# A change to a kernel

A Trainium2 kernel in raw Bass. Each change is traced through the code before it is run; then its result is given, and at the end why.

## The inputs

From the reference program:

~~~python
D_MODEL = 1024
BATCH = 1
SEQ = 512
DEPTH = 2
GRID_W = 64
CTX_LEN = 256
N_MIXERS = 2
RMS_EPS = 1e-6
RW_HEAD = 64
RW_WIDTH = D_MODEL
RW_HEADS = RW_WIDTH // RW_HEAD
W_LORA = 64
A_LORA = 64
RW_IN_COLS = 4 * RW_WIDTH + 2 * (W_LORA + A_LORA)
RW_MIX_COLS = 3 * RW_WIDTH + 2 * (W_LORA + A_LORA)
GN_EPS = 64e-5
DA_HEADS = 8
DA_HEAD = 64
DA_VHEAD = 2 * DA_HEAD
DA_QW = DA_HEADS * 2 * DA_HEAD
DA_VW = DA_HEADS * DA_VHEAD
DA_GW = DA_VW
DA_IN_COLS = 2 * DA_QW + DA_VW + DA_GW
SUBLN_EPS = 1e-5
ROPE_THETA = 10000.0
ROPE_FREQS = DA_HEAD // 4
Q_BLOCK = 128
N_A = (DEPTH + 1) // 2
N_B = DEPTH // 2
HEAD_DIM = 64
N_HEADS_MOBA = 6
N_HEADS_DIL = 6
N_HEADS_MEM = 4
D_MOBA = N_HEADS_MOBA * HEAD_DIM
D_DIL = N_HEADS_DIL * HEAD_DIM
D_MEM = N_HEADS_MEM * HEAD_DIM
D_MIX = D_MOBA + D_DIL + D_MEM
D_IN = 4 * D_MOBA + 4 * D_DIL + 2 * D_MEM
N_MEM = 256
MOBA_BLOCK = 256
MOBA_TOPK = 3
MOBA_Q_CHUNK = 32
DIL_PATTERNS = ((128, 1), (512, 4), (2048, 16))
EPS = 1e-6
def setup_inputs(seed=0):
    out = dict(first_inputs(seed))
    for name, value in second_inputs(seed + 1).items():
        if name != "x":
            out[name + "_2"] = value
    return out
def setup_inputs(seed=0):
    import zlib
    import numpy as np
    out = dict(_drawn_inputs(seed))
    spreads = {}
    factors = {'norm_g': 6.221,
     'rw_w2': 8.0,
     'rw_a0': 7.242,
     'rw_a2': 7.408,
     'rw_gn_g': 45.395,
     'rw_gn_b': 42.481,
     'da_qn': 8.0,
     'da_kn': 8.0,
     'da_lam': 8.0,
     'da_subln': 64.0,
     'mem_2': 2.775,
     'norm_g_2': 8.0,
     'mem_norm_g_2': 25.204,
     'qk_g_2': 8.0}
    for name, (base, spread) in spreads.items():
        noise = np.random.default_rng([zlib.crc32(name.encode()), seed]).standard_normal(out[name].shape)
        drawn = base * np.exp(spread * noise) if base else spread * noise
        out[name] = jnp.asarray(drawn.astype(out[name].dtype))
    for name, factor in factors.items():
        out[name] = (out[name] * factor).astype(out[name].dtype)
    return out
~~~

## The kernel

This version passes the check below. Parts that the changes do not touch are left out, as marked.

~~~python
from contextlib import ExitStack
import math
import numpy as np
import concourse.bass as bass
from concourse import mybir
ALU = mybir.AluOpType
ACT = mybir.ActivationFunctionType
F32 = mybir.dt.float32
F32R = mybir.dt.float32r
AX = mybir.AxisListType
NCTX, NLAT, NT = 256, 512, 768
NEG = -1.0e30
DECAY = math.exp(-0.5)
LAM_INIT = 0.8 - 0.6 * math.exp(-0.3)
NSLOT = 4
PCOLS = {}
_n = 0
for _name, _w in (("cs", 16), ("ada_b", 48), ("norm_g", 16), ("mu", 26), ("kk", 8), ("ka", 8), ("rk", 8),
                  ("gn_g", 8), ("gn_b", 8), ("a0", 16), ("qn", 1), ("kn", 1), ("subln", 1), ("ng2", 16),
                  ("mng2", 16), ("qkg", 12), ("lam", 256)):
    PCOLS[_name] = (_n, _w)
    _n += _w
NPAR = _n
CCOLS = {}
# ... lines 25 to 28 left out
NCON = _n
RCOLS = {"tri": (0, 512), "msk": (512, 512), "lvl": (1024, 2 * 6 * 128)}
NRC = 1024 + 1536
ACOLS = {"rot1": (0, 128), "rot2": (128, 128), "cos1": (256, 768), "sin1": (1024, 768)}
NAC = 1792
BCOLS = {"rot2": (0, 128), "cos2": (128, 512), "sin2": (640, 512), "mw1": (1152, 512), "mw2": (1664, 512)}
NBC = 2176
# ... lines 36 to 89 left out
class Prog:
    def __init__(self, nc, ctx):
        self.nc, self.ctx = nc, ctx
        self.q = {e: [] for e in ("pe", "act", "dve", "pool", "sp")}
        self.sem = {e: ctx.enter_context(nc.semaphore("s_" + e)) for e in self.q}
        self.n = {e: 0 for e in self.q}
        self.seen = {e: {} for e in self.q}
        self.slots = {}
    def wait(self, e, *toks):
        for t in toks:
            if t is None:
                continue
            if isinstance(t, list):
                self.wait(e, *t)
                continue
            s, v = t
            if self.seen[e].get(id(s), 0) < v:
                self.seen[e][id(s)] = v
                self.q[e].append(lambda eng, s=s, v=v: eng.wait_ge(s, v))
    def op(self, e, fn, *toks):
        self.wait(e, *toks)
        self.n[e] += 1
        s = self.sem[e]
        self.q[e].append(lambda eng: fn(eng).then_inc(s, 1))
        return (s, self.n[e])
    def quiet(self, e, fn, *toks):
        self.wait(e, *toks)
        self.q[e].append(fn)
    def dma(self, slot, dst, src, *toks, e="sp"):
        self.wait(e, *toks)
        if slot not in self.slots:
            self.slots[slot] = [self.ctx.enter_context(self.nc.semaphore("d_" + slot)), 0]
        r = self.slots[slot]
        r[1] += 16
        self.q[e].append(lambda eng, s=r[0]: eng.dma_start(dst, src).then_inc(s, 16))
        return (r[0], r[1])
    def last(self, e):
        return (self.sem[e], self.n[e]) if self.n[e] else None
    def play(self, e, eng):
        for f in self.q[e]:
            f(eng)
def build(nc, T):
    with ExitStack() as ctx:
        P = Prog(nc, ctx)
        body(nc, ctx, P, T)
        block = ctx.enter_context(nc.Block())
        @block.sync
        def _(e):
            P.play("sp", e)
        @block.gpsimd
        def _(e):
            P.play("pool", e)
        @block.scalar
        def _(e):
            P.play("act", e)
        @block.vector
        def _(e):
            P.play("dve", e)
        @block.tensor
        def _(e):
            P.play("pe", e)
def body(nc, ctx, P, T):
    def sb(c, name, cols):
        return c.enter_context(nc.sbuf_tensor(name, [128] + list(cols), F32))
    def pe(fn, *t):
        return P.op("pe", fn, *t)
    tables = [""]
    def act(out, in_, f, *t, scale=1.0, bias=0.0, accum=None):
        want = {ACT.Exp: "el", ACT.Ln: "el", ACT.Silu: "silu", ACT.Sigmoid: "sig", ACT.Tanh: "tanh"}.get(f)
        if want and want != tables[0]:
            tables[0] = want
            if want == "el":
                P.quiet("act", lambda e: e.preload_act_table_set("natural_log_exp_and_others"))
        if accum is None:
            return P.op("act", lambda e: e.activation(out, in_, f, bias=bias, scale=scale), *t)
        return P.op("act", lambda e: e.activation(out, in_, f, bias=bias, scale=scale, accum_out=accum), *t)
    def copy(e, out, in_, *t):
        if e == "act":
            return P.op("act", lambda g: g.activation(out, in_, ACT.Copy), *t)
        return P.op(e, lambda g: g.tensor_copy(out, in_), *t)
    def tt(e, out, a, b, o, *t):
        return P.op(e, lambda g: g.tensor_tensor(out, a, b, o), *t)
    def ts(e, out, a, s1, s2, o0, o1, *t):
        if o1 is None:
            return P.op(e, lambda g: g.tensor_scalar(out, a, s1, None, o0), *t)
        return P.op(e, lambda g: g.tensor_scalar(out, a, s1, s2, o0, o1), *t)
    def stt(out, a, s, b, o0, o1, *t):
        return P.op("dve", lambda g: g.scalar_tensor_tensor(out=out, in0=a, scalar=s, in1=b, op0=o0, op1=o1), *t)
    psum = ctx.enter_context(nc.psum_tensor("ps", [128, 8, 512], F32))
    bank_free = Banks()
    bank, bank2 = bank_free.take, bank_free.take2
    def mms(lst, *toks, skip=False):
        P.wait("pe", *toks)
        for k, (o, l, r, st, sp_) in enumerate(lst):
            f = lambda e, o=o, l=l, r=r, st=st, sp_=sp_: e.matmul(o, l, r, start=st, stop=sp_, skip_group_check=skip)
            if k == len(lst) - 1:
                return P.op("pe", f)
            P.quiet("pe", f)
    con = sb(ctx, "con", [NCON])
    par = sb(ctx, "par", [NPAR])
    t_con = P.dma("con", con[:, :], T["con"])
    t_par = P.dma("par", par[:, :], T["par"])
    P.t_in = [t_con, t_par]
    def C(name, a=0, n=None):
        o, w = CCOLS[name]
        return con[:, o + a:o + (w if n is None else a + n)]
    def Q(name, a=0, n=None):
        o, w = PCOLS[name]
        return par[:, o + a:o + (w if n is None else a + n)]
    ident, ones, blk = C("ident"), C("ones"), C("blk")
    EPS = {v: C("eps", k, 1) for k, v in enumerate((1e-6, 1e-5, 64e-5, 1e-12))}
    def transposes(lst, *toks):
        P.wait("pe", *toks)
        for k, (o, i) in enumerate(lst):
            f = lambda e, o=o, i=i: e.transpose(o, i, ident)
            if k == len(lst) - 1:
                return P.op("pe", f)
            P.quiet("pe", f)
    class Ring:
        now = None
        def __init__(self, c, name, n):
            self.buf, self.name, self.n, self.k = sb(c, name, [n, 8, 128]), name, n, 0
            self.free = [[P.last(e) for e in ("pe", "act", "dve", "pool")]] * n
            Ring.now = self
        def load(self, src):
            i = self.k % self.n
            self.k += 1
            return i, P.dma(f"{self.name}{i}", self.buf[:, i, :, :], src, self.free[i])
    sm = sb(ctx, "sm", [160])
    modcs = sb(ctx, "modc", [2, 24, 2])
# ... lines 220 to 222 left out
    def modulation(layer, done):
        modc, AB = modcs[:, layer], ABs[:, layer]
        R = Ring.now
        i = bank()
        P.wait("pe", bank_free[i], t_cs, t_con)
        for m in range(24):
            w, tw = R.load(T["ada"][layer, m])
# ... lines 230 to 235 left out
        bank_free[i] = [t1]
# ... lines 237 to 239 left out
    def rstd(src_sq, widths, R, lhs, eps, n, t_sq, *free, N=None):
        out = []
        for (a, b) in widths:
# ... lines 243 to 247 left out
            M = (src_sq[0] if N is None else N)[:, a:b]
            t3 = ts("dve", M, psum[:, i, 0:b - a], 0.5 / n, 0.5 * eps, ALU.mult, ALU.add, t1)
            bank_free[i] = [t3]
            t4 = tt("pool", M, M, R[:, a:b], ALU.mult, t2, t3)
            t5 = tt("pool", M, M, R[:, a:b], ALU.mult, t4)
            out.append(P.op("dve", lambda e, M=M, r=R[:, a:b]: e.scalar_tensor_tensor(
                out=r, in0=M, scalar=1.5, in1=r, op0=ALU.subtract, op1=ALU.mult, reverse0=True), t5))
        return out
    def spans(W):
        return [(0, 256), (256, 768)] if W == 768 else ([(0, 512)] if W == 512 else [(0, 256)])
    def normed(c, xT, W, hT, A, B, t_x, t_ab, tag, streams, *free):
        R = sb(c, "R" + tag, [W])
# ... lines 260 to 264 left out
        for k in range(8):
            for a, b, s in streams:
                t = stt(hT[:, k, a:b], xT[:, k, a:b], A(k, s), R[:, a:b], ALU.mult, ALU.mult, tr, t_ab, t_pe)
                if B is not None:
                    t = act(hT[:, k, a:b], hT[:, k, a:b], ACT.Identity, t, bias=B(k, s))
            last.append(t)
        return last
    def proj_cm(wsrc, hT, W, t_h, K=8):
        R = Ring.now
        w, tw = R.load(wsrc)
        res = []
        t = None
        for a, b in spans(W):
            i = bank()
            t = mms([(psum[:, i, 0:b - a], R.buf[:, w, k, :], hT[:, k, a:b], k == 0, k == K - 1) for k in range(K)],
                    tw, t_h, bank_free[i])
            res.append((i, a, b))
        R.free[w] = t
        return res, t
    def proj_tm(wsrc, hT, W, t_h, dst, e, *free):
        R = Ring.now
# ... lines 286 to 288 left out
        for n0 in range(0, W // 128, 4):
            n1 = min(W // 128, n0 + 4)
            i = bank()
            P.wait("pe", bank_free[i])
            for n in range(n0, n1):
                t = mms([(psum[:, i, 128 * (n - n0):128 * (n - n0) + 128], hT[:, k, 128 * n:128 * n + 128],
                          R.buf[:, w, k, :], k == 0, k == 7) for k in range(8)], tw, t_h)
            tc = copy(e, dst[:, n0:n1, :], psum[:, i, 0:128 * (n1 - n0)].rearrange("p (n c) -> p n c", c=128), t, *free)
            bank_free[i] = [tc]
            outs.append(tc)
        R.free[w] = t
        return outs
    def barrier():
        toks = [P.last(e) for e in ("pe", "act", "dve", "pool")]
        for e in P.q:
            P.wait(e, *toks)
    kit = Kit()
    kit.sb = sb
    kit.act = act
    kit.copy = copy
    kit.tt = tt
    kit.ts = ts
    kit.stt = stt
    kit.mms = mms
    kit.psum = psum
    kit.bank = bank
    kit.bank2 = bank2
    kit.bank_free = bank_free
# ... lines 317 to 339 left out
class Banks:
    def __init__(self):
        self.free = [[] for _ in range(8)]
        self.order = list(range(8))
    def __getitem__(self, i):
        return self.free[i]
    def __setitem__(self, i, toks):
        self.free[i] = toks
        self.order.append(i)
    def take(self):
        return self.order.pop(0)
    def take2(self):
        for i in self.order:
            j = i ^ 1
            if j in self.order:
                self.order.remove(i)
                self.order.remove(j)
                return min(i, j)
        raise RuntimeError("no two banks side by side")
def pace(*gens):
    left = [[0, n, g] for g, n in gens]
    while left:
        x = min(left, key=lambda x: (x[0] + 1) / x[1])
        x[0] += 1
        try:
            next(x[2])
        except StopIteration:
            left.remove(x)
def weave(*gens):
    gens = list(gens)
    while gens:
        for g in list(gens):
            try:
                next(g)
            except StopIteration:
                gens.remove(g)
class Kit:
    pass
def time_mix(nc, P, T, g_):
    sb, act, copy, tt, ts, stt, mms, psum = g_.sb, g_.act, g_.copy, g_.tt, g_.ts, g_.stt, g_.mms, g_.psum
    bank, bank_free, C, Q = g_.bank, g_.bank_free, g_.C, g_.Q
    ident, blk, modc, AB = g_.ident, g_.blk, g_.modcs[:, 0], g_.ABs[:, 0]
    transposes, rstd, spans, proj_cm, barrier = g_.transposes, g_.rstd, g_.spans, g_.proj_cm, g_.barrier
    t_con, t_par = g_.t_con, g_.t_par
    A = lambda k, s: AB[:, k, s:s + 1]
    B = lambda k, s: modc[:, k, s:s + 1]
# ... lines 386 to 389 left out
    xT = sb(cx, "xT0", [8, NT])
    t_x = P.dma("x", xT[:, :, :], T["x"], e="act")
    mods = {}
    weave(g_.modulation(0, mods))
# ... lines 394 to 398 left out
    w0b = sb(c, "w0b", [2, 1024])
    t_w2 = P.dma("lw2", lw2[:, :, :], T["lw2"])
    t_w0 = P.dma("w0b", w0b[:, :, :], T["w0b"])
    tl = sb(c, "tl", [NT])
    la = sb(c, "la", [NT])
# ... lines 404 to 407 left out
    kb = [sb(c, f"km{i}", [NT]) for i in range(2)]
    gbuf = [sb(c, f"gbuf{i}", [2, NT]) for i in range(2)]
    sqb = [sb(c, f"sqb{i}", [2, NT]) for i in range(1)] * 2
    sgb = [sb(c, f"sgb{i}", [1024]) for i in range(1)] * 2
    t_mu1 = ts("dve", omu[:, 0, :], Q("mu"), -1.0, 1.0, ALU.mult, ALU.add, t_par)
    t_mu2 = ts("dve", omu[:, 1, :], Q("mu"), 0.5, None, ALU.mult, None)
    t_zero = None
    for i in range(2):
        for cc in (0, 257, 770):
            t_zero = P.op("pool", lambda e, i=i, cc=cc: e.memset(pads[i][:, cc:cc + 1], 0.0))
    nmix = [0]
    padfree = [None, None]
    def mix(wsrc, mucol, dst, *free):
# ... lines 421 to 424 left out
        for (b, a, e_) in res:
            o = 1 if a == 0 else 2
            tp = copy("act", pad[:, a + o:e_ + o], psum[:, b, 0:e_ - a], t, t_zero, padfree[i])
            bank_free[b] = [tp]
        t1 = tt("dve", ss[:, 0:769], pad[:, 0:769], pad[:, 2:771], ALU.add, tp)
# ... lines 430 to 439 left out
    t_la = mix(T["rw_in"][33], 25, la)
    stored = []
    sfree = [None, None]
    sgfree = [None, None]
    M_ = {}
    def project(gp):
        u = gp % 2
        f = sfree[u]
        X = M_[gp] = {}
        X["k"] = mix(T["rw_in"][8 + gp], 8 + gp, kb[u], f)
        yield
        X["r"] = mix(T["rw_in"][gp], gp, s7[u][:, 2, :], f)
        yield
        X["v"] = mix(T["rw_in"][16 + gp], 16 + gp, s7[u][:, 4, :], f)
        yield
        res, t = proj_cm(T["rw_in"][24 + gp], hT, NT, t_h)
        for (i, a, b) in res:
            t = act(gbuf[u][:, 0, a:b], psum[:, i, 0:b - a], ACT.Silu, t, f)
            bank_free[i] = [t]
        X["g"] = t
        yield
    def post(gp):
        u = gp % 2
        X = M_[gp]
        S7, k = s7[u], kb[u]
        sq, rr = sqb[u][:, 0, :], sqb[u][:, 1, :]
        col = Q("kk", gp, 1)
        t = ts("dve", S7[:, 3, :], k[:, :], col, None, ALU.mult, None, X["k"], sfree[u])
        tq = act(sq, S7[:, 3, :], ACT.Square, t, P.last("dve"), P.last("pool"))
        yield
        t = rstd([sq], spans(NT), rr, blk, 1e-12, 1.0, tq)
        t_kk = tt("dve", S7[:, 3, :], S7[:, 3, :], rr, ALU.mult, t)
        yield
        tb = {}
        for d in range(2):
            bd, kd = S7[:, 0 if d == 0 else 5, :], S7[:, 1 if d == 0 else 6, :]
            for a, b in spans(NT):
                i = bank()
                t = mms([(psum[:, i, 0:b - a], lw2[:, 2 + d, 128 * gp:128 * gp + 128], la[:, a:b], True, True)],
                        t_w2, t_la, bank_free[i])
                ta = act(bd[:, a:b], psum[:, i, 0:b - a], ACT.Sigmoid, t, sfree[u], bias=Q("a0", 8 * d + gp, 1))
                bank_free[i] = [ta]
            t = ts("dve", kd, bd, -1.0, Q("ka", gp, 1), ALU.add, ALU.mult, ta)
            t_kd = stt(kd, kd, 1.0, k[:, :], ALU.add, ALU.mult, t, X["k"])
            tb[d] = (t_kd, stt(bd, bd, -1.0, S7[:, 3, :], ALU.mult, ALU.mult, ta, t_kk))
        yield
        bon = sq
        t = tt("dve", bon, S7[:, 1, :], S7[:, 6, :], ALU.add, tb[0][0], tb[1][0])
        t = stt(bon, bon, Q("rk", gp, 1), S7[:, 2, :], ALU.mult, ALU.mult, t, X["r"])
        for a, b in spans(NT):
            i = bank()
            t1 = mms([(psum[:, i, 0:b - a], blk, bon[:, a:b], True, True)], t, bank_free[i])
            t1 = tt("dve", gbuf[u][:, 1, a:b], psum[:, i, 0:b - a], S7[:, 4, a:b], ALU.mult, t1, X["v"], sfree[u])
            bank_free[i] = [t1]
        w = [tb[0], tb[1]]
        w = [tb[0][1], tb[1][1], t1, X["g"], X["v"], X["r"]]
        td = []
        for n in range(6):
            td.append(P.dma(f"st{n}", T["str"][gp, n], S7[:, :, 128 * n:128 * n + 128], *w))
        td.append(P.dma("sbg", T["bg"][gp], gbuf[u][:, :, :], *w))
        sfree[u] = td + [t1, tb[0][1], tb[1][1]]
        stored.extend(td)
        yield
    nsg = [0]
    def decays():
        for d in range(2):
            for n in range(6):
                u = nsg[0] % 2
                nsg[0] += 1
                for z in range(2):
                    i = bank()
                    t = mms([(psum[:, i, :], tl[:, 128 * n:128 * n + 128], lw2[:, d, 512 * z:512 * z + 512],
                              True, True)], t_w2, t_tl, bank_free[i])
                    t = tt("dve", sgb[u][:, 512 * z:512 * z + 512], psum[:, i, :], w0b[:, d, 512 * z:512 * z + 512],
                           ALU.add, t, t_w0, sgfree[0])
                    bank_free[i] = [t]
                t = act(sgb[u][:, :], sgb[u][:, :], ACT.Sigmoid, t)
                t = P.dma("sgst", T["sg"][d, n], sgb[u][:, :], t)
                sgfree[0] = t
                stored.append(t)
                yield
    weave(project(0))
    dg = decays()
    mg = g_.modulation(1, mods)
    for gp in range(8):
        fill = [(dg, 12), (mg, 25)] if gp == 0 else []
        if gp < 7:
            pace((post(gp), 4), (project(gp + 1), 4), *fill)
        else:
            weave(post(gp))
    P.t_mod = mods[1]
    barrier()
    c.close()
    c = ExitStack()
    rc = sb(c, "rc", [NRC])
    t_rc = P.dma("rc", rc[:, :], T["rc"])
    TRI = lambda d: rc[:, 256 * d:256 * d + 256]
    MSK = lambda d: rc[:, 512 + 256 * d:512 + 256 * d + 256]
    LVL = lambda d, l: rc[:, 1024 + (6 * d + l) * 128:1024 + (6 * d + l + 1) * 128]
    NL = 3
    ld = sb(c, "ld", [NL, 2, 2, 5, 128])
    sgl = sb(c, "sgl", [NL, 2, 256])
    oTs = sb(c, "oT", [2, 2, NT])
    trs_ = sb(c, "tr", [2, 2, 1792])
    inv = c.enter_context(nc.sbuf_tensor("inv", [128, 2, 2048], F32R))
    idr = c.enter_context(nc.sbuf_tensor("idr", [128, 128], F32R))
    t_idr = copy("dve", idr[:, :], ident, t_con)
    S = sb(c, "S", [2, 2, 2, 128])
    keep = sb(c, "keep", [3, 2, 2560])
    pcs = sb(c, "pcs", [3, 2, 4])
    K2 = {}
    for z in range(3):
        for d in range(2):
            o = 0
            for nm, w in (("rho", 256), ("Lb", 512), ("Lk", 512), ("kt", 256), ("bt", 256), ("vt", 256),
                          ("W1", 256), ("W2", 256)):
                K2[z, nm, d] = keep[:, z, d, o:o + w]
                o += w
    Ut2 = sb(c, "Ut", [2, 2, 256])
    F_ = [0, 1, 2, 3, 4, 5]
    B_ = [1, 0, 5, 4, 3, 2]
    hl = [(j, p) for j in range(2) for p in range(2)]
    X2 = {}
    hs = lambda ap, h: ap[:, 128 * h:128 * h + 128]
    b2 = lambda ap: ap.rearrange("p (q t) -> p q t", q=2)
    v4 = lambda ap: ap.rearrange("p (h t) -> p h t", h=4)
# ... lines 566 to 571 left out
    def fetch(u):
        g, m = divmod(u, 6)
        tile = (F_[m], B_[m])
        w = u % NL
        X = X2[u] = {}
        for d in range(2):
            a = 0 if d == 0 else 2
            src = T["str"][2 * g:2 * g + 2, tile[d], :, a:a + 5, :].rearrange("q p n t -> p q n t")
            f = readers.get(u - NL)
            t1 = P.dma(f"ld{w}{d}", ld[:, w, d].rearrange("p q n t -> p q (n t)"),
                       src.rearrange("p q n t -> p q (n t)"), stored, f)
            t2 = P.dma(f"sl{w}{d}", sgl[:, w, d, :], T["sg"][d, tile[d], :, 256 * g:256 * g + 256], f)
            X[d] = {"t_ld": t1, "t_sg": t2}
    t_osp = []
    def prepare(u):
# ... lines 587 to 590 left out
        w = u % NL
        pw = [P.last("pe"), P.last("dve"), P.last("act"), P.last("pool")]
        for d in range(2):
            X = x[d]
            X["tok"] = slice(128 * tile[d], 128 * tile[d] + 128)
            tr = trs_[:, u % 2]
            L5 = lambda nm, d=d: ld[:, w, d, :, {"b": 0, "kd": 1, "r": 2, "kk": 3, "v": 4}[nm] if d == 0 else
                                    {"r": 0, "kk": 1, "v": 2, "b": 3, "kd": 4}[nm], :]
            t_ld, t_sg = X["t_ld"], X["t_sg"]
            K_ = {nm: K2[z, nm, d] for nm in ("rho", "Lb", "Lk", "kt", "bt", "vt", "W1", "W2")}
            Pinv = at = tr[:, d, 0:256]
            AR = tr[:, d, 256:768].rearrange("p (q s t) -> p q s t", q=2, s=2)
            be, ka = tr[:, d, 768:1024], tr[:, d, 1024:1280]
            LKs = tr[:, d, 768:1280]
            LA = tr[:, d, 1280:1792]
            i = bank()
            t = mms([(psum[:, i, 256 * p:256 * p + 256], sgl[:, w, d, 128 * p:128 * p + 128], TRI(d),
                      True, True) for p in range(2)], t_sg, t_rc, bank_free[i])
            cum = psum[:, i, :].rearrange("p (q s t) -> p q s t", q=2, s=2)
            t1 = act(AR[:, :, 1, :], cum[:, :, 0, :], ACT.Exp, t, *pw)
            t2 = act(b2(Pinv), cum[:, :, 0, :], ACT.Exp, scale=-1.0)
            t3 = act(AR[:, :, 0, :], cum[:, :, 1, :], ACT.Exp)
            bank_free[i] = [t3]
            e0 = 63 if d == 0 else 0
            tpc = copy("pool", pcs[:, z, d, :].rearrange("p (q c) -> p q c", q=2), AR[:, :, 1, e0:128:64], t1, *pw)
            ta2 = tt("dve", AR[:, :, 0, :], AR[:, :, 0, :], L5("kk"), ALU.mult, t3, t_ld)
            ta1 = tt("dve", AR[:, :, 1, :], AR[:, :, 1, :], L5("r"), ALU.mult, t1, tpc, t_ld)
            tb = tt("pool", b2(be), b2(Pinv), L5("b"), ALU.mult, t2, t_ld, *pw)
            tk_ = tt("dve", b2(ka), b2(Pinv), L5("kd"), ALU.mult, t2, t_ld)
            X["tro"] = copy("pool", b2(K_["rho"]), AR[:, :, 1, :], ta1)
            i = bank()
            t = transposes([(psum[:, i, 128 * p:128 * p + 128], b2(be)[:, p, :]) for p in range(2)] +
                           [(psum[:, i, 256 + 128 * p:384 + 128 * p], b2(ka)[:, p, :]) for p in range(2)],
                           tb, tk_, bank_free[i])
            t4 = copy("act", K_["bt"], psum[:, i, 0:256], t)
            t5 = copy("act", K_["kt"], psum[:, i, 256:512])
            bank_free[i] = [t5]
            i = bank()
            t = transposes([(psum[:, i, 128 * p:128 * p + 128], AR[:, p, 0, :]) for p in range(2)] +
                           [(psum[:, i, 256 + 128 * p:384 + 128 * p], L5("v")[:, p, :]) for p in range(2)],
                           ta2, t_ld, bank_free[i])
            readers.setdefault(u, []).extend([t, ta1, ta2, tb, tk_])
            t6 = copy("act", at, psum[:, i, 0:256], t, tk_, tb)
            t7 = copy("act", K_["vt"], psum[:, i, 256:512])
            bank_free[i] = [t7]
            X.update(t7=t7, t6=t6)
            yield
            msk = MSK(d).rearrange("p (s t) -> p s t", s=2)
            got = []
            for which, src in ((0, be), (1, ka)):
                for j in range(2):
                    i = bank()
                    t = mms([(psum[:, i, 256 * p:256 * p + 256], b2(src)[64 * j:64 * j + 64, p, :],
                              AR[64 * j:64 * j + 64, p, :, :], True, True) for p in range(2)],
                            ta1, ta2, bank_free[i])
                    got.append((which, j, i, t))
            for which, j, i, t in got:
                pv = psum[:, i, :].rearrange("p (q s t) -> p q s t", q=2, s=2)
# ... lines 649 to 652 left out
                t = tt("dve", strict, pv[:, :, 0, :], msk[:, 0, :].unsqueeze(1).to_broadcast([128, 2, 128]),
                       ALU.mult, t)
                t_L = tt("dve", incl, pv[:, :, 1, :], msk[:, 1, :].unsqueeze(1).to_broadcast([128, 2, 128]),
                         ALU.mult)
                bank_free[i] = [t_L]
                if which == 0:
                    t_LA = t_L
            yield
            i = bank()
            t = mms([(psum[:, i, 64 * (2 * p + j):64 * (2 * p + j) + 64], hs(LKs, 2 * j + p),
                      K_["vt"][:, 64 * (2 * p + j):64 * (2 * p + j) + 64], True, True) for j, p in hl],
                    t_L, t7, bank_free[i])
            X["t_y0"] = copy("act", K_["W2"], psum[:, i, 0:256], t)
            bank_free[i] = [X["t_y0"]]
            X.update(LA=LA, at=at, K=K_, tpc=tpc, t_LA=t_LA)
            yield
    def invert(u):
        x = X2[u]
        pw = [P.last("pe"), P.last("dve"), P.last("act"), P.last("pool")]
        for d in range(2):
            X = x[d]
            D, E, Y, NTb = (inv[:, d, 512 * w:512 * w + 512] for w in range(4))
            LA, t_LA = X["LA"], X["t_LA"]
            lv = lambda l, d=d: LVL(d, l).unsqueeze(1).to_broadcast([128, 4, 128])
            idb = ident.unsqueeze(1).to_broadcast([128, 4, 128])
            t = tt("dve", v4(E), v4(LA), lv(0), ALU.mult, t_LA, *pw)
            X["t_e"] = tt("dve", v4(E), v4(E).bitcast(F32), idb, ALU.add, t)
            i = bank()
            t = mms([(psum[:, i, 128 * h:128 * h + 128], hs(E, h), idr[:, :], True, True) for h in range(4)],
                    X["t_e"], t_idr, bank_free[i])
            X["t_d"] = copy("act", D, psum[:, i, :], t)
            bank_free[i] = [X["t_d"]]
            X["t_n"] = tt("pool", v4(NTb), v4(LA), lv(1), ALU.mult, t_LA, *pw)
            X.update(D=D, E=E, Y=Y, NTb=NTb, lv=lv)
        yield
        for l in range(1, 6):
            for d in range(2):
                X = x[d]
                i = bank()
                t = mms([(psum[:, i, 128 * h:128 * h + 128], hs(X["NTb"], h), hs(X["D"], h), True, True)
                         for h in range(4)], X["t_n"], X["t_d"], bank_free[i])
                X["ty"] = copy("act", X["Y"], psum[:, i, :], t)
                bank_free[i] = [X["ty"]]
                if l < 5:
                    X["t_n"] = tt("pool", v4(X["NTb"]), v4(X["LA"]), X["lv"](l + 1), ALU.mult, t)
            yield
            for d in range(2):
                X = x[d]
                i = bank()
                td = mms([(psum[:, i, 128 * h:128 * h + 128], hs(X["E"], h), hs(X["Y"], h), True, True)
                          for h in range(4)], X["ty"], X["t_e"], bank_free[i])
                if l < 5:
                    i2 = bank()
                    te = mms([(psum[:, i2, 128 * h:128 * h + 128], hs(X["Y"], h), hs(X["E"], h), True, True)
                              for h in range(4)], bank_free[i2])
                X["t_d"] = tt("dve", X["D"], X["D"].bitcast(F32), psum[:, i, :], ALU.add, td)
                bank_free[i] = [X["t_d"]]
                if l < 5:
                    X["t_e"] = tt("dve", X["E"], X["E"].bitcast(F32), psum[:, i2, :], ALU.add, te)
                    bank_free[i2] = [X["t_e"]]
            yield
        for d in range(2):
            X = x[d]
            i = bank()
            t = mms([(psum[:, i, 128 * h:128 * h + 128], hs(X["D"], h), idr[:, :], True, True)
                     for h in range(4)], X["t_d"], bank_free[i])
            X["t_e"] = copy("act", X["E"], psum[:, i, :], t)
            bank_free[i] = [X["t_e"]]
            i = bank()
            t = mms([(psum[:, i, 128 * h:128 * h + 128], hs(X["LA"], h), hs(X["D"], h).bitcast(F32), True, True)
                     for h in range(4)], bank_free[i])
            idb = ident.unsqueeze(1).to_broadcast([128, 4, 128])
            t1 = tt("pool", v4(X["D"]), idb, v4(X["D"]).bitcast(F32), ALU.subtract, t)
            X["ty"] = tt("dve", X["Y"], X["D"].bitcast(F32), psum[:, i, :], ALU.add, t1)
            bank_free[i] = [X["ty"]]
        yield
        for d in range(2):
            X = x[d]
            i = bank()
            t = mms([(psum[:, i, 128 * h:128 * h + 128], hs(X["Y"], h), hs(X["E"], h), True, True)
                     for h in range(4)], X["ty"], X["t_e"], bank_free[i])
            X["t_e"] = tt("dve", X["LA"], X["E"].bitcast(F32), psum[:, i, :], ALU.add, t)
            bank_free[i] = [X["t_e"]]
        yield
        for d in range(2):
            X = x[d]
            W1, W2 = X["K"]["W1"], X["K"]["W2"]
            i = bank()
            t = mms([(psum[:, i, 64 * (2 * p + j):64 * (2 * p + j) + 64], hs(X["LA"], 2 * j + p),
                      W2[:, 64 * (2 * p + j):64 * (2 * p + j) + 64], True, True) for j, p in hl],
                    X["t_e"], X["t_y0"], bank_free[i])
            X["t_w2"] = copy("act", W2, psum[:, i, 0:256], t)
            bank_free[i] = [X["t_w2"]]
            i = bank()
            t = mms([(psum[64 * j:64 * j + 64, i, 128 * p:128 * p + 128],
                      X["at"][:, 64 * (2 * p + j):64 * (2 * p + j) + 64], hs(X["LA"], 2 * j + p), True, True)
                     for j, p in hl], X["t6"], bank_free[i])
            X["t_w1"] = copy("act", W1, psum[:, i, 0:256], t)
            bank_free[i] = [X["t_w1"]]
    def chain(u):
# ... lines 753 to 760 left out
        K_ = {(nm, d): K2[z, nm, d] for nm in ("rho", "Lb", "Lk", "kt", "bt", "vt", "W1", "W2") for d in range(2)}
        Ut = Ut2[:, u % 2]
        for s in range(2):
            half = (s, 1 - s)
            iu = bank()
            P.wait("pe", bank_free[iu])
            for d in range(2):
                r0 = 64 * half[d]
                w1 = b2(K_["W1", d])
                t_u = mms([(psum[r0:r0 + 64, iu, 128 * p:128 * p + 128], w1[:, p, r0:r0 + 64],
                            S[:, d, s_cur[d], p, :], True, True) for p in range(2)], x[d]["t_w1"], t_s[d])
            for d in range(2):
                r0 = 64 * half[d]
# ... lines 774 to 776 left out
            for d in range(2):
                r0 = 64 * half[d]
                if s == 0:
                    x[d]["io"] = bank()
                    P.wait("pe", bank_free[x[d]["io"]])
                io = x[d]["io"]
                x[d]["t_os"] = mms([(psum[:, io, 256 * s + 64 * p:256 * s + 64 * p + 64], S[:, d, s_cur[d], p, :],
                                     b2(K_["rho", d])[:, p, r0:r0 + 64], True, True) for p in range(2)],
                                   x[d]["tro"])
            yield
            for d in range(2):
# ... lines 788 to 792 left out
                for p in range(2):
                    o_ = psum[:, i, 128 * p:128 * p + 128]
                    cs = slice(128 * p, 128 * p + 128)
                    lst += [(o_, K_["kt", d][r0:r0 + 64, cs], K_["vt", d][r0:r0 + 64, cs], True, False),
                            (o_, K_["bt", d][r0:r0 + 64, cs], Ut[r0:r0 + 64, d, cs], False, True)]
                ts_ = mms(lst, x[d]["t_u"], bank_free[i])
                pc = b2(pcs[:, z, d, :])[:, :, half[d]:half[d] + 1]
# ... lines 800 to 810 left out
        for d in range(2):
            X = x[d]
            i = bank()
            lst = []
            for j, p in hl:
                o_ = psum[64 * j:64 * j + 64, i, 128 * p:128 * p + 128]
                cs = slice(64 * (2 * p + j), 64 * (2 * p + j) + 64)
                lst += [(o_, K_["vt", d][:, cs], hs(K_["Lk", d], 2 * j + p), True, False),
                        (o_, Ut[:, d, cs], hs(K_["Lb", d], 2 * j + p), False, True)]
            t = mms(lst, X["t_u"], bank_free[i])
            first = (tile[d], d) in ((0, 0), (1, 1), (2, 0), (3, 0), (4, 1), (5, 1))
            od = oT[:, :, X["tok"]]
            src = psum[:, i, 0:256].rearrange("p (q t) -> p q t", q=2)
            if first:
                t1 = copy("act", od, src, t, ofree[g % 2])
            else:
                t1 = tt("dve", od, od, src, ALU.add, t, t_o[g])
            bank_free[i] = [t1]
            io = X["io"]
            for s in range(2):
                hf = s if d == 0 else 1 - s
                o2 = oT[:, :, 128 * tile[d] + 64 * hf:128 * tile[d] + 64 * hf + 64]
                t1 = tt("dve", o2, o2, psum[:, io, 256 * s:256 * s + 128].rearrange("p (q t) -> p q t", q=2),
                        ALU.add, t1, X["t_os"])
            bank_free[io] = [t1]
            t_o[g].append(t1)
            yield
        if m == 5:
            ofree[g % 2] = P.dma(f"os{g % 2}", T["o"][:, 2 * g:2 * g + 2, :], oT, t_o[g])
            t_osp.append(ofree[g % 2])
    fetch(0)
    fetch(1)
    weave(prepare(0))
    fetch(2)
    pace((invert(0), 14), (prepare(1), 6))
    for u in range(24):
        if u + 3 < 24:
            fetch(u + 3)
        parts = [(chain(u), 7)]
        if u + 1 < 24:
            parts.append((invert(u + 1), 14))
        if u + 2 < 24:
            parts.append((prepare(u + 2), 6))
        pace(*parts)
    barrier()
    for e in P.q:
        P.wait(e, t_osp)
    c.close()
    c = ExitStack()
    g_.Ring(c, "wo", 6)
    yT = sb(c, "yT", [8, NT])
    xT = sb(c, "xTb", [8, NT])
    t_xl = P.dma("xl", xT[:, :, :], T["x"], e="act")
    ol = [sb(c, f"ol{i}", [NT]) for i in range(4)]
    bgl = [sb(c, f"bgl{i}", [2, NT]) for i in range(4)]
    sq4 = [sb(c, f"sq4{i}", [2, NT]) for i in range(2)]
    t_y = []
    lfree = [None] * 4
    def readout(gp):
        u = gp % 4
        o, bg = yT[:, gp, :], bgl[u]
        to = P.dma(f"ol{u}", ol[u][:, :], T["o"][:, gp, :], lfree[u], e="act")
        tb = P.dma(f"bgl{u}", bg[:, :, :], T["bg"][gp], lfree[u], e="act")
        yield
        sq, rr = sq4[gp % 2][:, 0, :], sq4[gp % 2][:, 1, :]
        for a, b in spans(NT):
            i = bank()
            t = mms([(psum[:, i, 0:b - a], blk, ol[u][:, a:b], True, True)], to, bank_free[i])
            t = stt(o[:, a:b], psum[:, i, 0:b - a], -1.0 / 64, ol[u][:, a:b], ALU.mult, ALU.add, t)
            bank_free[i] = [t]
        yield
        tq = act(sq, o, ACT.Square, t, P.last("pool"), P.last("dve"))
        yield
        tr_ = rstd([sq], spans(NT), rr, blk, 64e-5, 64.0, tq)
        yield
        t = tt("dve", o, o, rr, ALU.mult, tr_)
        t = ts("dve", o, o, Q("gn_g", gp, 1), Q("gn_b", gp, 1), ALU.mult, ALU.add, t)
        t = tt("dve", o, o, bg[:, 1, :], ALU.add, tb, t)
        t = tt("dve", o, o, bg[:, 0, :], ALU.mult, t)
        lfree[u] = [t, P.last("pe")]
        t_y.append(t)
    weave(readout(0), readout(1))
    weave(readout(2), readout(3))
    weave(readout(4), readout(5))
    weave(readout(6), readout(7))
    for k in range(8):
        res, t = proj_cm(T["rw_out"][k], yT, NT, t_y)
        for (i, a, b) in res:
# ... lines 899 to 901 left out
            bank_free[i] = [tx]
    P.t_x1 = P.dma("xs", T["x1"], xT[:, :, :], tx)
    barrier()
    for e in P.q:
        P.wait(e, P.t_x1)
    c.close()
class Scratch:
    def __init__(self, sb, c, W, tag, n):
        self.sets = [(sb(c, f"sq{tag}{i}", [W]), sb(c, f"R{tag}{i}", [W]), sb(c, f"tm{tag}{i}", [512])) for i in range(n)]
        self.free = [None] * n
        self.k = 0
    def take(self):
        i = self.k % len(self.sets)
        self.k += 1
        return i
def norm_rope(g_, buf, W, gcol, sc, t, table=None, a0=0):
# ... lines 918 to 931 left out
    n = W - a0
    tm = g_.mms([(g_.psum[:, i, 0:n], rot, buf[:, a0:W], True, True)], t, t_tab, g_.bank_free[i])
    t1 = g_.tt("dve", tmp[:, 0:n], g_.psum[:, i, 0:n], sin, ALU.mult, tm)
    g_.bank_free[i] = [t1]
    t2 = g_.tt("pool", buf[:, a0:W], buf[:, a0:W], cos, ALU.mult, tm)
    t3 = g_.tt("dve", buf[:, a0:W], buf[:, a0:W], tmp[:, 0:n], ALU.add, t1, t2)
    sc.free[u] = [t, t3]
    yield t3
def diff_layer(nc, P, T, g_):
    sb, act, copy, tt, ts, stt, mms, psum = g_.sb, g_.act, g_.copy, g_.tt, g_.ts, g_.stt, g_.mms, g_.psum
    bank, bank2, bank_free, C, Q = g_.bank, g_.bank2, g_.bank_free, g_.C, g_.Q
    modc, AB = g_.modcs[:, 1], g_.ABs[:, 1]
# ... lines 944 to 948 left out
    ac = sb(c, "ac", [NAC])
    t_ac = P.dma("ac", ac[:, :], T["ac"])
    g_.Ring(c, "wd", 5)
    t_ab = P.t_mod
    cx = ExitStack()
    xT = sb(cx, "xT1", [8, NT])
    t_x = P.dma("x1l", xT[:, :, :], T["x1"], P.t_x1)
    A = lambda k, s: AB[:, k, s:s + 1]
    B = lambda k, s: modc[:, k, s:s + 1]
# ... lines 958 to 973 left out
    def two(name, cols):
        return [sb(c, f"{name}{i}", cols) for i in range(2)]
    qb, kb, vb, gb = two("qb", [512]), two("kb", [NT]), two("vb", [6, 128]), two("gb", [512])
    sc = Scratch(sb, c, NT, "a", 3)
    NP_ = 3
    p0 = [sb(c, f"p0{i}", [NT]) for i in range(NP_)]
    p1 = [sb(c, f"p1{i}", [NT]) for i in range(NP_)]
    aT = two("aT", [6, 512])
    st = [sb(c, f"st{i}", [8]) for i in range(NP_)]
    cos, sin = ac[:, 512:1024], ac[:, 1280:1792]
    table = (ac[:, 0:128], cos, sin, t_ac)
# ... lines 985 to 990 left out
    def project(h):
# ... lines 992 to 994 left out
        res, t = proj_cm(T["da_in"][h], hl, 512, t_h)
        tq = copy("act", q[:, :], psum[:, res[0][0], :], t, f)
        bank_free[res[0][0]] = [tq]
        yield
        res, t = proj_cm(T["da_in"][8 + h], hT, NT, t_h)
        for (i, a0, a1) in res:
            tk = copy("act", k[:, a0:a1], psum[:, i, 0:a1 - a0], t, f)
            bank_free[i] = [tk]
        yield
# ... lines 1004 to 1017 left out
        bank_free[res[0][0]] = [tg]
# ... lines 1019 to 1026 left out
    def attend(h):
# ... lines 1028 to 1031 left out
        S = {}
        def scores(qt):
            u = npair[0] % NP_
            npair[0] += 1
            s_ = st[u]
            pr = (p0[u], p1[u])
            te = []
            for cc in range(2):
                i = bank2()
                t = mms([(psum[:, i + (a0 // 512), 0:a1 - a0], q[64 * cc:64 * cc + 64, 128 * qt:128 * qt + 128],
                          k[64 * cc:64 * cc + 64, a0:a1], True, True) for a0, a1 in ((0, 512), (512, 768))],
                        tq, tk, bank_free[i], bank_free[i + 1])
                sp_ = psum[:, i:i + 2, :].rearrange("p a n -> p (a n)")[:, 0:768]
# ... lines 1045 to 1049 left out
                bank_free[i + 1] = [t]
                te.append(t)
            S[qt] = (u, te)
        def combine(qt):
            u, te = S[qt]
            s_ = st[u]
            pr = (p0[u], p1[u])
            t = P.op("dve", lambda e, s_=s_: e.reciprocal(s_[:, 4:6], s_[:, 2:4]), te)
# ... lines 1058 to 1060 left out
            for n0, n1 in ((0, 4), (4, 6)):
                i = bank()
                t = transposes([(psum[:, i, 128 * (n - n0):128 * (n - n0) + 128], pr[0][:, 128 * n:128 * n + 128])
                                for n in range(n0, n1)], ta, bank_free[i])
                t2 = copy("dve" if n0 else "act", aT[b][:, n0:n1, 128 * qt:128 * qt + 128],
                          psum[:, i, 0:128 * (n1 - n0)].rearrange("p (n c) -> p n c", c=128), t, fin[b])
                bank_free[i] = [t2]
                t_at.append(t2)
            pfree[u] = [t, ta]
        scores(0)
# ... lines 1071 to 1081 left out
        bank_free[i] = [t]
# ... lines 1083 to 1104 left out
        bank_free[i] = [tx]
    P.x2, P.t_x2 = x2, tx
    barrier()
    c.close()
def second_block(nc, P, T, g_):
    sb, act, copy, tt, ts, stt, mms, psum = g_.sb, g_.act, g_.copy, g_.tt, g_.ts, g_.stt, g_.mms, g_.psum
    bank, bank2, bank_free, C, Q = g_.bank, g_.bank2, g_.bank_free, g_.C, g_.Q
# ... lines 1112 to 1122 left out
    def two(name, cols):
        return [sb(c, f"{name}{i}", cols) for i in range(2)]
    qb, kb, vb, gb = two("qc", [512]), two("kc", [512]), two("vc", [4, 128]), two("gc", [512])
    sc = Scratch(sb, c, 512, "c", 3)
    NP_ = 4
    pr = [sb(c, f"pc{i}", [512]) for i in range(NP_)]
    aT = [sb(c, f"aTc{i}", [4, 512]) for i in range(3)]
    st = [sb(c, f"stc{i}", [8]) for i in range(NP_)]
# ... lines 1131 to 1152 left out
        bank_free[res[0][0]] = [tq]
# ... lines 1154 to 1156 left out
        bank_free[res[0][0]] = [tk]
# ... lines 1158 to 1168 left out
        bank_free[res[0][0]] = [tg]
# ... lines 1170 to 1175 left out
    def attend(pi):
# ... lines 1177 to 1180 left out
        io = bank()
        P.wait("pe", bank_free[io])
        t_at = {0: [], 1: []}
        a_ = {}
        S = {}
# ... lines 1186 to 1224 left out
        tpv = []
        def values(j):
            nkt = 4 if kind < 2 else 2
            lst = []
            for z in range(nkt):
                q0 = 128 * z if kind < 2 else 0
                lst.append((psum[64 * j:64 * j + 64, io, q0:512], v[:, z, 64 * j:64 * j + 64],
                            aT[a_[j]][:, z, q0:512], z == 0, z == nkt - 1))
            t = mms(lst, t_at[j], tv, skip=True)
            afree[a_[j]] = [t]
            tpv.append(t)
# ... lines 1236 to 1248 left out
        bank_free[io] = [t]
        fin[b] = [tpv[-1], t]
        t_y.append(t)
    for l in range(2):
        cl = ExitStack()
        A = lambda k, s: Q("ng2", 8 * l + k, 1)
# ... lines 1255 to 1272 left out
        cl.close()
        P.wait("act", P.last("pe"), P.last("dve"))
        P.wait("dve", P.last("pe"), P.last("act"))
    t = P.dma("out", T["out"], x2[:, :, :], t_x)
    P.wait("sp", t)
def kernel(**inputs):
    import numpy as _np
# ... lines 1280 to 1282 left out
    I = {k: _np.asarray(v) for k, v in inputs.items()}
    def cm(a):
        return a.T.reshape(8, 128, -1).transpose(1, 0, 2)
    def wb(w):
        n = w.shape[-1] // 128
        lead = w.shape[:-2]
        k = len(lead)
        a = w.reshape(*lead, 8, 128, n, 128)
        return _np.ascontiguousarray(a.transpose(*range(k), k + 2, k + 1, k, k + 3))
    def cols(v):
        return v.reshape(-1, 128).T
    con, rc, ac, bc = constants()
    par = _np.zeros((128, NPAR), _np.float32)
    def put(name, a):
        o, w = PCOLS[name]
        par[:, o:o + w] = a.reshape(128, w)
# ... lines 1299 to 1308 left out
    two = lambda v: _np.tile(v, 2)[:, None]
# ... lines 1310 to 1333 left out
    T, feed = {}, {}
    for k, a in arrays.items():
        a = _np.ascontiguousarray(a)
        feed["in_" + k] = a
        T[k] = nc.dram_tensor("in_" + k, a.shape, _mybir.dt.float32, kind="ExternalInput").ap()
    for k, shape in (("str", (8, 6, 128, 7, 128)), ("bg", (8, 128, 2, 768)), ("sg", (2, 6, 128, 1024)),
                     ("o", (128, 8, 768))):
        T[k] = nc.dram_tensor("s_" + k + "_dram", shape, _mybir.dt.float32, kind="Internal").ap()
    T["x1"] = nc.dram_tensor("x1s", (128, 8, 768), _mybir.dt.float32, kind="Internal").ap()
    T["out"] = nc.dram_tensor("out_x", (128, 8, 512), _mybir.dt.float32, kind="ExternalOutput").ap()
# ... lines 1344 to 1348 left out
~~~

## The check

Each version is built for the chip and then run in the instruction-level simulator with its race detector on. The run must end, and the outputs must be finite and agree with the reference within bounds. A version can fail by a data race, a semaphore race, a deadlock, NaN or inf, wrong values, a read of memory that it has not written, or a refusal by the build. The simulator fills memory that was never written with NaN and refuses most reads of bytes that still belong to an earlier tile.

## Change 1, to the kernel above

~~~diff
--- before.py
+++ after.py
@@ -495,8 +495,8 @@
         w = [tb[0][1], tb[1][1], t1, X["g"], X["v"], X["r"]]
         td = []
         for n in range(6):
-            td.append(P.dma(f"st{n}", T["str"][gp, n], S7[:, :, 128 * n:128 * n + 128], *w))
-        td.append(P.dma("sbg", T["bg"][gp], gbuf[u][:, :, :], *w))
+            td.append(P.dma(f"st{n}", T["str"][gp, n], S7[:, :, 128 * n:128 * n + 128], *w, e="pool"))
+        td.append(P.dma("sbg", T["bg"][gp], gbuf[u][:, :, :], *w, e="pool"))
         sfree[u] = td + [t1, tb[0][1], tb[1][1]]
         stored.extend(td)
         yield
@@ -514,7 +514,7 @@
                            ALU.add, t, t_w0, sgfree[0])
                     bank_free[i] = [t]
                 t = act(sgb[u][:, :], sgb[u][:, :], ACT.Sigmoid, t)
-                t = P.dma("sgst", T["sg"][d, n], sgb[u][:, :], t)
+                t = P.dma("sgst", T["sg"][d, n], sgb[u][:, :], t, e="pool")
                 sgfree[0] = t
                 stored.append(t)
                 yield
@@ -618,6 +618,7 @@
             tb = tt("pool", b2(be), b2(Pinv), L5("b"), ALU.mult, t2, t_ld, *pw)
             tk_ = tt("dve", b2(ka), b2(Pinv), L5("kd"), ALU.mult, t2, t_ld)
             X["tro"] = copy("pool", b2(K_["rho"]), AR[:, :, 1, :], ta1)
+            yield
             i = bank()
             t = transposes([(psum[:, i, 128 * p:128 * p + 128], b2(be)[:, p, :]) for p in range(2)] +
                            [(psum[:, i, 256 + 128 * p:384 + 128 * p], b2(ka)[:, p, :]) for p in range(2)],
@@ -677,13 +678,16 @@
             idb = ident.unsqueeze(1).to_broadcast([128, 4, 128])
             t = tt("dve", v4(E), v4(LA), lv(0), ALU.mult, t_LA, *pw)
             X["t_e"] = tt("dve", v4(E), v4(E).bitcast(F32), idb, ALU.add, t)
-            i = bank()
-            t = mms([(psum[:, i, 128 * h:128 * h + 128], hs(E, h), idr[:, :], True, True) for h in range(4)],
-                    X["t_e"], t_idr, bank_free[i])
-            X["t_d"] = copy("act", D, psum[:, i, :], t)
-            bank_free[i] = [X["t_d"]]
             X["t_n"] = tt("pool", v4(NTb), v4(LA), lv(1), ALU.mult, t_LA, *pw)
             X.update(D=D, E=E, Y=Y, NTb=NTb, lv=lv)
+        yield
+        for d in range(2):
+            X = x[d]
+            i = bank()
+            t = mms([(psum[:, i, 128 * h:128 * h + 128], hs(X["E"], h), idr[:, :], True, True) for h in range(4)],
+                    X["t_e"], t_idr, bank_free[i])
+            X["t_d"] = copy("act", X["D"], psum[:, i, :], t)
+            bank_free[i] = [X["t_d"]]
         yield
         for l in range(1, 6):
             for d in range(2):
@@ -842,15 +846,15 @@
     fetch(1)
     weave(prepare(0))
     fetch(2)
-    pace((invert(0), 14), (prepare(1), 6))
+    pace((invert(0), 15), (prepare(1), 8))
     for u in range(24):
         if u + 3 < 24:
             fetch(u + 3)
         parts = [(chain(u), 7)]
         if u + 1 < 24:
-            parts.append((invert(u + 1), 14))
+            parts.append((invert(u + 1), 15))
         if u + 2 < 24:
-            parts.append((prepare(u + 2), 6))
+            parts.append((prepare(u + 2), 8))
         pace(*parts)
     barrier()
     for e in P.q:
~~~

### Trace

1. The diff by hunks.
- Hunk 1: the six `st{n}` stores and `sbg` move from the SP queue to the Pool queue. They read `S7`, `gbuf[u]` and write `T["str"]`, `T["bg"]`.
- Hunk 2: `sgst` moves to Pool. It reads `sgb`, writes `T["sg"]`.
- Hunk 3: a `yield` in `prepare` between the `tro` copy and the first transposes.
- Hunk 4: in `invert`, the E-to-D transposing matmuls leave the first `d` loop for a second loop behind a new `yield`. D is named `X["D"]`, E `X["E"]`.
- Hunk 5: `pace` weights 14 to 15 and 6 to 8.

2. Stores, data before the read. `P.dma` calls `self.wait(e, *toks)` with e="pool", so Pool itself waits for `w = [tb[0][1], tb[1][1], t1, X["g"], X["v"], X["r"]]` before `dma_start`. Slots 1 and 6 are written by `t_kd`, which is absent from `w`. The `bon` add waits on `tb[0][0], tb[1][0]`, and `t1` follows through PE, so `t1` covers them. The `seen` map is per engine, so a wait that SP once made is not assumed for Pool. The tokens travel with the call.

3. Stores, reuse of the source. Does the next writer of `s7[u]` wait? `sfree[u] = td + [...]` holds the completion tokens at full multiples of 16. `project(gp+2)` passes `f` to each `mix` and the SiLU, and `post` passes `sfree[u]`. The inside of `mix` is partly left out, but its tokens do not change. For `sgb`, both entries are one buffer, and every add in `decays` passes `sgfree[0]`.

4. Semaphore values. `st0` reaches 16 for gp=0, 32 for gp=1, and 128 for gp=7. While gp=1 runs, `project(2)` is given `sfree[0]` before the last segment of `post(1)`, so the store of gp=0 is awaited on the way to that of gp=1. For gp=6 and gp=7 there is no `project(8)`: 112 and 128 can both be in flight. Can SP's wait for 112 be met by increments of gp=7? The Trainium skill (DMA: Bandwidth & Descriptors) says that two transfers sharing one semaphore can fill each other's count, and that queue order is not completion order. The hazardous use would be one that trusts 112 alone. `fetch(0)` passes all of `stored` to the `ld` DMA, so SP goes on to 128, the sum of all eight stores, before it reads anything. The data is therefore safe. A strict semaphore detector could object, though the two increments shared one issuing queue before and share one now. This remains a residual doubt. `sgst` has one transfer at a time: DVE waits for it before the next add, and the next store depends on that add.

5. DRAM reads. `T["str"]` is read after SP waits for `stored`. The `sl` DMA passes only `f`, but it sits behind those waits on the same SP stream, and `stored` includes every `sgst` token. Those are completion waits, so the change of store queue does not open it. `T["bg"]` is read much later from the ACT queue; `sbg` is also in `stored`, and ACT reaches that point only after work fed by `ld` and a `barrier()`.

6. SBUF release after `c.close()`. `barrier` waits only for compute tokens, so stores of gp=7 may be pending. The `rc` DMA is on SP with no tokens, and formerly stood behind the stores on one queue. Could it overwrite `s7[1]` or `gbuf[1]`? `rc` is the first allocation of the new scope, 2560 words. The lines that open the old scope are left out, so the address cannot be formed. `kb`, `gbuf`, `sqb`, `sgb` come after `w0b` (2048 words), `tl` and `la` (768 each) and `lw2` (its `[:, 2 + d, ...]` use needs at least 4 × 1024), totalling at least 7680 words if laid out in order. So `gbuf` lies beyond 2560. `s7` is not printed; nothing shown places it under `rc`. The other early writer, `idr` on DVE, had no order with the stores before either, and its tokens are the same. `ld` waits for `stored`.

7. Pool queue progress. Could Pool stall for ever? Every added wait names a token created earlier in the emission order, by ACT, DVE or PE. Those engines' earlier instructions likewise wait only on earlier tokens. DVE waits for `sgst`, which waits for an ACT sigmoid emitted before it. The order is acyclic.

8. Pool legality. Sources are SBUF, destinations DRAM, F32 to F32, with no cast or transpose. A plain store is allowed from Pool. One `st{n}` has about 128 × 7 = 896 runs of 512 bytes. Six make 5376, at 16 bytes each about 84 KiB a side, inside 16 partitions × 16 KiB = 256 KiB.

9. `prepare`, u=2 in iteration 0. Before the new yield it writes AR, be, ka in `trs_[:, 0]`, and rho in `keep` slot 2. During the gap `chain(0)` uses its keep slot 0 and `invert(1)` uses `trs_[:, 1]`. After it, transposes wait on `tb, tk_, bank_free[i]`, and then `ta2, t_ld`. The `t5` copy without tokens directly follows `t4` on ACT, which waits for the same PE token. No bank is held over this yield, since `bank_free[i] = [t3]` returned the earlier one.

10. Input slots. `readers[u]` is filled later within `prepare(u)`. At iteration u, `fetch(u + 3)` needs `readers[u]`; `prepare(u)` ended in iteration u-2 (or the prologue for 0 and 1). For u=20, `fetch(23)` reads `readers[20]`, finished in iteration 18. The completed list exists.

11. `invert`. The first loop writes E and NTb behind `pw` for both d. `X.update(D=D, E=E, ...)` runs before the yield, so the second loop finds its names per direction. PE waits for `X["t_e"], t_idr`; ACT writes `X["D"]` after that PE token. Old readers of D from the preceding inversion are covered through DVE's `pw` and `t_e`. Loop l=1 begins after another yield and waits for `X["t_n"], X["t_d"]`. No second `invert` runs in the same `pace`, so the single `inv` buffer is safe.

12. Banks and counts. Across yields `chain` holds the two `io` banks; the moved blocks take and return one each. `prepare` now yields 4 times per direction, 8 in all; `invert` has 1+1+10+1+1 yields and a final segment, 15. `pace` runs every generator to `StopIteration`, so weights alter only interleaving.

13. Weighing. No certain fault appears. The riskiest new access is the `rc` load, no longer behind the stores on SP; the printed allocations put `gbuf` beyond it, while `s7` is unseen. For the stored data, `fetch` with `stored` closes the order. The residual is a detector complaint over the shared `st{n}` semaphore at gp=6 and 7. The forecast is a pass.

Verdict before the run: it passes the check (chance of passing: 81 in 100).

### Result

The version failed with a data race.

~~~text
RaceCondition: Single-core race (core 0)
WRITE(S) without proper synchronization with prior op READ(s70) that updates d_st0 to 112, but this WRITE only waited on d_st0 >= 96. The prior op is SDMA packets on SWDGE queue 0 (qPoolDynamic) engines 0,1,2,3,4,5,6,7,8,9,10,11,12,13,14,15 (#54 on engine 0).
Prior Instruction I-994 :  PL DMACopy wait:S[s_dve]>=242 out=[dt.float32@s_str_dram_set+4128768:[[128, 896], [1, 1], [1, 128]]] in=[dt.float32@s70_set:[[5376, 128], [768, 7], [1, 128]]] queue=qPoolDynamic mode=Copy oob_is_err=True cce_op=AluOpType.bypass single_packet=False ant_dge_precooked=False  update:S[d_st0]+=16
Current Instruction I-6671 : DVE Memset out=[dt.float32@S_set:[[1024, 128], [1, 1024]]] mode=Const constant=0  update:S[s_dve]++1
~~~

## Trying a fix

The DVE memset of `S` writes over bytes of `s70`, while the Pool store through `d_st0` still reads them. Its value 112 is 7 × 16, so it is the `st0` store of gp=6, which has `u` = 0. The memset side had waited only for 96, the store of gp=5. `barrier()` collects compute tokens, and `c.close()` then frees `s7`. Before hunk 1, `project(7)` issued its last weight load on SP behind the gp=6 stores; PE waited for that load, whose ring packets write after the earlier reads, and `barrier()` passed PE's progress on. The `e="pool"` on the `st{n}` line removed that cover. The stores' own completions must precede the release, for every engine and all of `stored`, because `gbuf` and `sgb` are freed there too.

~~~diff
--- before.py
+++ after.py
@@ -530,4 +530,6 @@
     P.t_mod = mods[1]
     barrier()
+    for e in P.q:
+        P.wait(e, stored[::-1])
     c.close()
     c = ExitStack()
~~~

Each engine now waits for `st{n}` and `sbg` at 128 and `sgst` at 192 before reusing the scope, so the memset and the `rc` load follow every store. The reversed list meets the highest value first; `seen` then drops 112, whose wait gp=7 increments could disturb, also in `fetch`. All stores are emitted earlier, so no cycle arises, and no space is added. A second fault hidden in the rescheduled `prepare` or `invert` remains possible but unlikely. Chance of passing: 90 in 100.

The patched version passed the check.

The run confirms that completion waits before `c.close()` remove the reported race and that no second fault showed; the patched version was not run on a chip. The patch cures the fault and keeps every store on Pool. It gives up the overlap of the last stores with the next scope's first work on all engines, PE included. That is more than the rule asks: PE writes no SBUF, and only the engines and DMA queues that write the reused bytes need to be ordered after the stores' reads. Whether the in-order list would also have passed was not tested, and no other hunk was tested alone.

## Why change 1 failed

The rule that decides the case is that bytes may be rewritten by an engine, or by a DMA on another queue, only once the DMA that reads them is known to have finished reading, and its full count shows that. It comes from the message and from the Trainium skill (DMA: Bandwidth & Descriptors).

Before the change, order within a ring supplied this for `s70` through a later weight load. A chip is exposed too, since nothing orders the two accesses, though actual corruption was not run.

The trace in hindsight. Step 6 failed. It saw that `barrier` omits the stores, then examined mainly `rc`, and said `idr` "had no order with the stores before either". That was false for the `gp` = 6 stores, whose reads the later SP load in `project(7)` had ordered. The step never considered `S = sb(c, "S", [2, 2, 2, 128])`, allocated in the same new scope, and read an unknown address as reassurance.

Step 3 followed only a next user of `s7[u]` in the `gp` loop. The last users, `gp` = 6 and 7, have none; their successor is the next scope. Listing the final token of each store and seeking a wait before `c.close()` would have shown the gap, which the patched version closes there. Step 5's wait on `stored` binds SP and whatever depends on its loads, not an independent DVE write. Step 13 carried the error of step 6 forward: it called the `rc` load the riskiest new access and left only a detector complaint over the shared semaphore as the residual. The `S` memset and the placement of `s70` are not in the printed code, but the lost order is.

To carry over. When stores move to another DMA queue, take the last store from each buffer and find what orders its reads before the first write to the reused bytes, for every engine or queue that may write them. A completion wait before the scope closes is the plainest such order. Check also whether a later load on the old queue had been supplying that order.
